# A change to a kernel

A Trainium2 kernel in raw Bass. Each change is traced through the code before it is run; then its result is given, and at the end why.

## The inputs

From the reference program:

~~~python
D_MODEL = 1024
BATCH = 1
SEQ = 512
DEPTH = 2
N_MIXERS = 2
RMS_EPS = 1e-6
L2_EPS = 1e-6
GDN_HEADS = 8
GDN_DK = 128
GDN_DV = 128
GDN_CONV = 4
GDN_CHUNK = 64
GDN_QK_WIDTH = GDN_HEADS * GDN_DK
GDN_V_WIDTH = GDN_HEADS * GDN_DV
GDN_IN_WIDTH = 2 * GDN_QK_WIDTH + 2 * GDN_V_WIDTH + 2 * GDN_HEADS
DIL_GROUPS = ((128, 1), (512, 4), (2048, 16))
N_DIL_GROUPS = 3
DIL_HEADS_PER_GROUP = 8
DIL_HEAD_DIM = 64
DIL_TOTAL_HEADS = N_DIL_GROUPS * DIL_HEADS_PER_GROUP
DIL_IN_WIDTH = 3 * DIL_TOTAL_HEADS * DIL_HEAD_DIM
DIL_OUT_WIDTH = DIL_HEADS_PER_GROUP * DIL_HEAD_DIM
ALIBI_MAX_BIAS = 8.0
FFN_HIDDEN = -(-8 * D_MODEL // (3 * 256)) * 256
GRID_W = 64
CTX_LEN = 256
N_MLA = (DEPTH + 1) // 2
N_HYENA = DEPTH // 2
MLA_HEADS = 16
QK_NOPE = 64
QK_ROPE = 32
QK_DIM = QK_NOPE + QK_ROPE
V_HEAD = 64
Q_LORA = 512
KV_LORA = 256
ROPE_THETA = 10000.0
Q_BLOCK = 128
HY_BANDS = 16
HY_POS_DIM = 1 + 2 * HY_BANDS
HY_FILTER_HIDDEN = 64
HY_DECAY_SLOW = math.log(100.0) / 1.5
def setup_inputs(seed=0):
    out = dict(first_inputs(seed))
    for name, value in second_inputs(seed + 1).items():
        if name != "x":
            out[name + "_2"] = value
    return out
def setup_inputs(seed=0):
    import zlib
    import numpy as np
    out = dict(_drawn_inputs(seed))
    spreads = {}
    factors = {'norm_mix': 3.857,
     'norm_ffn': 3.834,
     'gdn_norm_w': 6.998,
     'dil_q_norm': 8.0,
     'dil_k_norm': 8.0,
     'mla_g_q_2': 8.0,
     'mla_g_kv_2': 3.535,
     'hy_f_freq1_2': 3.749,
     'hy_f_freq2_2': 44.319,
     'hy_b_out_2': 157.681,
     'ffn_conv_b_2': 26.856,
     'norm_ffn_g_2': 8.0,
     'hy_b_in_2': 31.617,
     'hy_conv_b_2': 36.325,
     'hy_decay_2': 3.703}
    for name, (base, spread) in spreads.items():
        noise = np.random.default_rng([zlib.crc32(name.encode()), seed]).standard_normal(out[name].shape)
        drawn = base * np.exp(spread * noise) if base else spread * noise
        out[name] = jnp.asarray(drawn.astype(out[name].dtype))
    for name, factor in factors.items():
        out[name] = (out[name] * factor).astype(out[name].dtype)
    return out
~~~

## The kernel

This version passes the check below. Parts that the changes do not touch are left out, as marked.

~~~python
import concourse.bass as bass
from concourse import mybir
from concourse.alu_op_type import AluOpType as ALU
from contextlib import ExitStack
# ... lines 5 to 10 stand in the diff
T = 512
D = 1024
KD = D // P
TB = T // P
# ... lines 15 to 27 stand in the diff
        self.ring, self.segments, self.landed, self.used = ring, segments, landed, used
        self.start, self.previous, self.after, self.index = {}, [], [], {}
        n, last, count = 0, [None] * SLOTS, [0] * SLOTS
        self.segment_of = []
        for at, seg in enumerate(segments):
            self.start[seg.name] = n
# ... lines 34 to 40 stand in the diff
                self.after.append(count[s])
                self.segment_of.append(at)
                n += 1
        self.total, self.issued = n, 0
    def slot(self, j):
        return self.ring[:, j, :]
# ... lines 47 to 54 stand in the diff
            s = self.segments[self.segment_of[m]]
            v = m - self.start[s.name]
            self.load(sp, s, v // s.slots, v % s.slots, None)
            self.issued += 1
    def issue(self, sp, name):
        first, seg = self.start[name], self.segments[self.index[name]]
# ... lines 61 to 64 left out
        rounds = (n - u) // q
# ... lines 66 to 83 left out
            self.issued += 1
    def used_up(self, eng, name, u):
# ... lines 86 to 92 stand in the diff
        with eng.Fori(0, full) as i:
            for j in range(step):
# ... lines 95 to 100 left out
class Chain:
    def __init__(self, eng, sem):
        self.eng, self.sem, self.base, self.origin, self.k, self.per = eng, sem, 0, 0, 0, 0
    def unit(self, u, per):
        assert self.k == self.per, (self.k, self.per)
        self.origin, self.k, self.per = u * per + self.base, 0, per
    def begin(self):
        assert self.k == self.per
        self.origin, self.k, self.per = self.base, 0, 0
    def stop(self):
        self.base, self.k = self.base + self.k, 0
    def end(self, n):
        assert self.k == self.per, (self.k, self.per)
        self.base += n * self.per
        self.origin, self.k, self.per = self.base, 0, 0
    def __call__(self, ins):
        self.k += 1
        ins.then_inc(self.sem, 1)
        self.eng.wait_ge(self.sem, self.origin + self.k)
def bcast(ap, axis, n):
    v = ap.unsqueeze(axis)
    shape = list(v.shape)
    shape[axis] = n
    return v.to_broadcast(shape)
def network(nc, inp, const, out):
    with ExitStack() as ctx:
        def sb(name, shape):
            return ctx.enter_context(nc.sbuf_tensor(name, shape, F32))
        made = {}
        def sem(name):
            if name not in made:
                made[name] = nc.alloc_semaphore(name)
            return made[name]
# ... lines 134 to 138 left out
        xT = sb("xT", [P, KD, T])
        hT = sb("hT", [P, KD, T])
        ring = sb("ring", [P, SLOTS, SLOT])
        ident = sb("ident", [P, P])
        ones = sb("ones", [P, P])
        csilu = sb("csilu", [P, KD, 2])
        rstd = sb("rstd", [P, 2, T])
        psum = ctx.enter_context(nc.psum_tensor("psum", [P, 8, 512], F32))
        bank = [psum[:, b, :] for b in range(8)]
        placed, rows = {}, 0
# ... lines 149 to 187 left out
        cols = sb("cols", [P, groups * P, 1])
        def col(name, i=0):
            return cols[:, placed[name] + i, :]
        def cols2(name, at, n):
            return cols[:, placed[name] + at:placed[name] + at + n, 0]
        modc = sb("modc", [P, 2, 48, 2])
# ... lines 194 to 208 stand in the diff
            if len(shape) == 3:
                return v.rearrange("p (a b c) -> p a b c", b=shape[1], c=shape[2])
            return v
        dve_chain = Chain(nc.vector, sem("dve_chain"))
# ... lines 213 to 215 left out
        def base(name, n):
            b = counted.get(name, 0)
            counted[name] = b + n
            return b
        def view(pattern, **kw):
            return lambda s, a=0, b=None: s[:, a:b].rearrange(pattern, **kw)
# ... lines 222 to 240 stand in the diff
            vrows = take(groups, P)
            with nc.Block() as block:
                @block.sync
                def _(sp):
                    sp.dma_start(ident[:, :], const["ident"]).then_inc(sem("ident_in"), 16)
                    sp.dma_start(ones[:, :], const["ones"]).then_inc(sem("ident_in"), 16)
                    sp.dma_start(xtok, inp["x"].rearrange("b (c p) d -> p (b c) d", p=P)).then_inc(sem("x_in"), 16)
                    sp.wait_ge(sem("rows_clear"), 1)
                    for g, r, k, c, width, src in row_loads:
                        sp.dma_start(vrows[r:r + k, g, c:c + width], src).then_inc(sem("rows_in"), 16)
                    stream.prefetch(sp)
                @block.gpsimd
                def _(pool):
                    nc.gpsimd.memset(eps_col[:, :], EPS)
                    nc.gpsimd.memset(vrows, 0.0).then_inc(sem("rows_clear"), 1)
# ... lines 256 to 271 left out
                def _(dve):
                    for k in range(KD):
                        dve.wait_ge(sem("x_turned"), k + 1)
                        nc.vector.tensor_copy(xT[:, k, :], bank[k % 4]).then_inc(sem("x_evac"), 1)
                    for b in range(-(-groups // 4)):
                        n = min(4, groups - 4 * b)
                        dve.wait_ge(sem("rows_turned"), b + 1)
                        nc.vector.tensor_copy(cols[:, 4 * b * P:(4 * b + n) * P, 0], bank[4 + b][:, 0:n * P]).then_inc(sem("cols_ready"), 1)
        class Norm:
            def __init__(self, tag, src, dst, n, width, gains, shifts=None, tokens=T, b=7, r=0):
# ... lines 282 to 287 left out
                if shifts is not None:
                    self.scaled, self.c0 = sem("norm_scaled"), base("norm_scaled", n)
            def act(self, act, after=None):
                for k in range(self.n):
                    nc.scalar.activation(self.dst[:, k, :], self.src[:, k, :], ACT.Square).then_inc(self.squares, 1)
                act.wait_ge(self.summed, self.m0 + 1)
                if after is not None:
                    after.wait(act)
                nc.scalar.activation(rstd[:, self.r, 0:self.tokens], bank[self.b][:, 0:self.tokens], ACT.Sqrt,
                                     bias=eps_col[:, :], scale=1.0 / self.width).then_inc(self.rooted, 1)
                if self.shifts is not None:
                    for k in range(self.n):
                        act.wait_ge(self.scaled, self.c0 + k + 1)
                        nc.scalar.activation(self.dst[:, k, :], self.dst[:, k, :], ACT.Identity, bias=self.shifts(k),
                                             scale=self.gains(k)).then_inc(self.ready, 1)
            def pe(self, pe):
                for k in range(self.n):
                    pe.wait_ge(self.squares, self.s0 + k + 1)
                    m = nc.tensor.matmul(bank[self.b][:, 0:self.tokens], ones[:, :], self.dst[:, k, :], start=(k == 0), stop=(k == self.n - 1))
                m.then_inc(self.summed, 1)
            def dve(self, dve):
# ... lines 309 to 311 left out
                for k in range(self.n):
                    if self.shifts is None:
                        nc.vector.scalar_tensor_tensor(out=self.dst[:, k, :], in0=self.src[:, k, :], scalar=self.gains(k),
                                                       in1=rs, op0=ALU.mult, op1=ALU.mult).then_inc(self.ready, 1)
                    else:
# ... lines 317 to 396 stand in the diff
            norm = Norm("o", xT, hT, KD, D, lambda k: col("final_g", k)) if final else None
            src = hT if final else xT
            with nc.Block() as block:
                @block.sync
                def _(sp):
                    for c in range(TB):
                        sp.wait_ge(sem("y_evac"), 2 * (c + 1))
                        sp.dma_start(out[0, c * P:(c + 1) * P, :], ytok[:, c, :]).then_inc(sem("y_out"), 16)
                    sp.wait_ge(sem("y_out"), 16 * TB)
                @block.tensor
                def _(pe):
                    if final:
                        norm.pe(pe)
                        norm.wait(pe)
# ... lines 411 to 417 left out
                def _(act):
                    if final:
                        norm.act(act)
                @block.vector
                def _(dve):
                    if final:
                        dve_chain.begin()
                        norm.dve(dve)
                        dve_chain.stop()
# ... lines 427 to 468 stand in the diff
                return nc.vector.scalar_tensor_tensor(out=g, in0=modc[:, layer, 24 * kind + KD:24 * kind + 2 * KD, w], scalar=1.0,
                                                      in1=cols2(name, at, KD), op0=ALU.add, op1=ALU.mult)
# ... lines 471 to 566 stand in the diff
        def stage_mla():
            clear_arena()
# ... lines 569 to 620 left out
                    m.then_inc(sem("unit_done"), 1)
# ... lines 622 to 635 left out
                    m.then_inc(sem("unit_done"), 1)
# ... lines 637 to 726 left out
                def _(sp):
                    stream.issue(sp, "mla_heads")
# ... lines 729 to 749 left out
                        m.then_inc(sem("unit_done" if p else "k2_made"), 1)
# ... lines 751 to 874 left out
        def project(otok, oT, seg, gate, tiles=KD):
# ... lines 876 to 878 left out
                def _(sp):
                    stream.issue(sp, seg)
# ... lines 881 to 890 left out
                def _(dve):
                    for k in range(KD):
                        dve.wait_ge(sem("o_turned"), o0 + k + 1)
                        nc.vector.tensor_copy(oT[:, k, :], bank[k]).then_inc(sem("oT_evac"), 1)
                    add_projection(dve, seg, gate)
# ... lines 896 to 1003 left out
                def _(sp):
                    sp.dma_start(feats[0:33, :], const["hy_z"]).then_inc(sem("mlp_in"), 16)
                    sp.dma_start(w1[0:33, :], inp["hy_f_w1_2"][0]).then_inc(sem("mlp_in"), 16)
                    sp.dma_start(w2[0:64, :], inp["hy_f_w2_2"][0]).then_inc(sem("mlp_in"), 16)
                @block.tensor
                def _(pe):
                    pe.wait_ge(sem("mlp_in"), 48)
                    nc.tensor.matmul(bank[0][0:64, :], w1[0:33, :], feats[0:33, :], start=True, stop=True).then_inc(sem("mlp_made"), 1)
                    pe.wait_ge(sem("mlp_h"), 1)
                    nc.tensor.matmul(bank[1][0:64, :], w2[0:64, :], h1[0:64, :], start=True, stop=True).then_inc(sem("mlp_made"), 1)
# ... lines 1014 to 1038 left out
                def _(sp):
                    pass
# ... lines 1041 to 1045 left out
                            pe.wait_ge(sem("gated"), 4)
# ... lines 1047 to 1127 left out
                            nc.vector.tensor_tensor(vg[:, m, :], vg[:, m, :], x1[:, m, :], ALU.mult).then_inc(sem("gated"), 1)
# ... lines 1129 to 1132 left out
                def _(sp):
                    stream.issue(sp, "hy_out")
                @block.tensor
                def _(pe):
                    projection(pe, "hy_out", vg)
# ... lines 1138 to 1147 left out
        def stage_gdn():
# ... lines 1149 to 1163 left out
            CW = placed["gdn_conv"]
# ... lines 1165 to 1191 left out
                        def product(t, b):
                            for k in range(KD):
                                m = nc.tensor.matmul(bank[b], w[:, t, k, :], hT[:, k, :], start=(k == 0), stop=(k == KD - 1))
                            return m
# ... lines 1196 to 1206 left out
                        product(2, 5).then_inc(sem("unit_done"), 1)
# ... lines 1208 to 1286 left out
            def pair(b):
                return psum[:, b:b + 2, :].rearrange("p a (h t) -> p (a h) t", t=C)
# ... lines 1289 to 1472 left out
                def _(sp):
                    stream.issue(sp, "gdn_out")
# ... lines 1475 to 1509 left out
        DH, GROUPS, RES, PAIRS = 64, 3, 4, 4
        def stage_dilated():
# ... lines 1512 to 1524 left out
            B_S, B_T, B_O, B_P, B_X = 0, 2, 4, 5, 7
# ... lines 1526 to 1533 left out
            with nc.Block() as block:
# ... lines 1535 to 1550 left out
                        m.then_inc(sem("unit_done" if t % 3 == 2 else "dil_made"), 1)
# ... lines 1552 to 1686 left out
                def _(dve):
# ... lines 1688 to 1712 left out
                    def attend(hp, more):
                        for n in range(2 * RES):
# ... lines 1715 to 1717 left out
                            for a, b, s, d in ((0, T, bank[B_S], r * T), (T, T + P, bank[B_S + 1][:, 0:P], RES * T), (T + P, T + 2 * P, bank[B_S + 1][:, P:2 * P], RES * T + P)):
                                g = (a > 0) + (a > T)
                                ins = nc.vector.scalar_tensor_tensor(out=logits[:, a:b], in0=dist[:, d:d + b - a], scalar=slopes[:, hp, h * GROUPS + g:h * GROUPS + g + 1],
# ... lines 1721 to 1744 left out
            with nc.Block() as block:
                @block.sync
                def _(sp):
                    stream.issue(sp, "dil_out")
                @block.tensor
                def _(pe):
# ... lines 1751 to 1753 left out
                    for t in range(KD):
                        for k in range(PAIRS):
                            m = nc.tensor.matmul(bank[t], w[:, k, t * P:(t + 1) * P], oT[:, k, :], start=(k == 0), stop=(k == PAIRS - 1))
                        m.then_inc(sem("dil_out_ready" if t < KD - 1 else "unit_done"), 1)
                @block.vector
                def _(dve):
                    for t in range(KD):
                        if t < KD - 1:
                            dve.wait_ge(sem("dil_out_ready"), t + 1)
# ... lines 1763 to 1774 stand in the diff
                return lambda u: [(lambda s: s[:, 0:words].rearrange("p (k c) -> p k c", k=k), g)]
            segment(5, "mla_dq", 1, square_loads(inp["mla_w_dq_2"][0]))
# ... lines 1777 to 1794 left out
        def dilated_segments():
            g = inp["dil_w_in"][0].rearrange("(k p) (t g u c) -> u t g p k c", p=P, t=3, g=3, c=P)
            segment(3, "dil_in", 12, lambda r, j: [
                ((lambda s, n=n: s[:, n * D:(n + 1) * D].rearrange("p (k c) -> p k c", k=KD)), g[r, j, n]) for n in range(3)],
                slots=3, by_round=True)
# ... lines 1800 to 1815 stand in the diff
        stage_load()
        if on(1):
            before = list(made)
# ... lines 1819 to 1842 stand in the diff
    t = np.arange(T)
# ... lines 1844 to 1857 left out
    d0 = t4 - np.arange(T)[None, None, :]
    d0 = np.where((d0 >= 0) & (d0 <= 128), d0, far).astype(f).reshape(P, 4 * T)
# ... lines 1860 to 1897 left out
    arrays, inp, const = {}, {}, {}
# ... lines 1899 to 1901 left out
        inp[name] = nc.dram_tensor("in_" + name, a.shape, F32, kind="ExternalInput").ap()
# ... lines 1903 to 1909 left out
~~~

## The check

Each version is built for the chip and then run in the instruction-level simulator with its race detector on. The run must end, and the outputs must be finite and agree with the reference within bounds. A version can fail by a data race, a semaphore race, a deadlock, NaN or inf, wrong values, a read of memory that it has not written, or a refusal by the build. The simulator fills memory that was never written with NaN and refuses most reads of bytes that still belong to an earlier tile. The race detector takes semaphore waits and drains, with what follows from them, as order. Queue order serves between TensorE's matmuls and transposes, except in the row-tile case below; on another engine it does not order a compute instruction's write after an earlier compute instruction's read, whatever the distance. It also counts as data races, when nothing orders them, two engines on one PSUM bank and 32-partition quadrant, reads included; two matmuls from different row tiles of one tiling mode into one bank and quadrant; and two Pool instructions in which different Q7 cores both read or both write the same 16 partitions, the cores being counted from each operand's start partition. A wait on an engine's compute instruction covers its earlier compute instructions. Most reads of SBUF or PSUM bytes last written under another tensor's name are refused, padding included.

## Change 1, to the kernel above

~~~diff
--- before.py
+++ after.py
@@ -5,6 +5,7 @@
 import numpy as np
 START, STOP = 1, 8
 F32 = mybir.dt.float32
+F32R = mybir.dt.float32r
 ACT = mybir.ActivationFunctionType
 AX_X = mybir.AxisListType.X
 P = 128
@@ -15,13 +16,14 @@
 EPS = 1e-6
 FH = 2816
 FT = FH // P
+FTH = FT // 2
 GH = 8
 CTX = 256
 KEYS = CTX + T
 SLOTS, SLOT = 4, 4096
 class Segment:
-    def __init__(self, name, n, loads, slots=SLOTS, by_round=False):
-        self.name, self.n, self.slots = name, n, slots
+    def __init__(self, name, n, loads, slots=SLOTS, by_round=False, shift=0):
+        self.name, self.n, self.slots, self.shift = name, n, slots, shift
         self.loads = loads if by_round else (lambda r, j: loads(r * slots + j))
 class Stream:
     def __init__(self, ring, segments, landed, used):
@@ -34,7 +36,7 @@
             self.index[seg.name] = at
             seg.dmas = len(seg.loads(0, 0))
             for u in range(seg.n):
-                s = u % seg.slots
+                s = (u + seg.shift) % seg.slots
                 self.previous.append(last[s])
                 last[s] = n
                 count[s] += 16 * seg.dmas
@@ -47,8 +49,9 @@
     def load(self, sp, seg, r, j, previous):
         if previous is not None:
             sp.wait_ge(self.used, previous + 1)
+        slot = (j + seg.shift) % seg.slots
         for dst, src in seg.loads(r, j):
-            sp.dma_start(dst(self.slot(j)), src).then_inc(self.landed[j], 16)
+            sp.dma_start(dst(self.slot(slot)), src).then_inc(self.landed[slot], 16)
     def prefetch(self, sp):
         while self.issued < self.total and self.previous[self.issued] is None:
             m = self.issued
@@ -86,7 +89,7 @@
         eng.wait_ge(self.used, u + (self.start[name] + 1))
     def arrived(self, eng, name, i, j):
         seg, first = self.segments[self.index[name]], self.start[name]
-        eng.wait_ge(self.landed[j], i * (16 * seg.dmas) + self.after[first + j])
+        eng.wait_ge(self.landed[(j + seg.shift) % seg.slots], i * (16 * seg.dmas) + self.after[first + j])
 def rounds(eng, n, body, step=SLOTS):
     full = n // step
     if full >= 2:
@@ -194,15 +197,22 @@
         eps_col = sb("eps_col", [P, 1])
         gain = sb("gain", [P, 2 * KD, 1])
         arena_words = (nc.sbuf_bytes_remaining() if callable(nc.sbuf_bytes_remaining) else nc.sbuf_bytes_remaining) // 4 - 64
-        arena = sb("arena", [P, arena_words])
-        arena_use = [0]
-        def clear_arena():
+        arena, arena_use, stages = None, [0], [0]
+        owned = ctx.enter_context(ExitStack())
+        def clear_arena(*split):
+            nonlocal arena
+            owned.close()
+            stages[0] += 1
+            tensors = [owned.enter_context(nc.sbuf_tensor(f"{name}_{stages[0]}", shape, F32R)) for name, shape in split]
+            left = arena_words - sum(int(np.prod(shape[1:])) for _, shape in split)
+            arena = owned.enter_context(nc.sbuf_tensor(f"arena_{stages[0]}", [P, left], F32))
             arena_use[0] = 0
+            return tensors
         def take(*shape):
             n = int(np.prod(shape))
             a = arena_use[0]
             arena_use[0] += n
-            assert arena_use[0] <= arena_words, (arena_use, arena_words)
+            assert arena_use[0] <= arena.shape[1], (arena_use, arena.shape)
             v = arena[:, a:a + n]
             if len(shape) == 2:
                 return v.rearrange("p (a b) -> p a b", b=shape[1])
@@ -222,19 +232,17 @@
         def square_loads(w):
             g = w.rearrange("(k p) (u c) -> u p k c", p=P, c=4 * P)
             return lambda u: [(lambda s: s[:, 0:4096].rearrange("p (k c) -> p k c", k=KD), g[u])]
-        def pair_loads(w):
-            g = w.rearrange("(k p) (h u c) -> h u p k c", p=P, h=2, c=2 * P)
-            return lambda u: [
-                ((lambda s, h=h: s[:, 0:4096].rearrange("p (k h c) -> p k h c", k=KD, h=2)[:, :, h, :]), g[h, u])
-                for h in range(2)]
-        def down_loads(w):
-            g = w.rearrange("(k p) (u c) -> u p k c", p=P, c=P)
-            return lambda u: [(lambda s: s[:, 0:FT * P].rearrange("p (k c) -> p k c", k=FT), g[u])]
+        def tile_loads(w, half):
+            g = w.rearrange("(k p) (h u c) -> h u p k c", p=P, h=2, c=P)
+            return lambda r, j: [(lambda s: s[:, 0:D].rearrange("p (k c) -> p k c", k=KD), g[j % 2, r * 2 + (j // 2 + half * FTH)])]
+        def down_loads(w, half):
+            g = w.rearrange("(h k p) (u c) -> h u p k c", h=2, p=P, c=P)[half]
+            return lambda r, j: [(lambda s: s[:, 0:FTH * P].rearrange("p (k c) -> p k c", k=FTH), g[r * SLOTS + j])]
         segments = []
         segs_of = {}
-        def segment(stage, name, n, loads, slots=SLOTS, by_round=False):
+        def segment(stage, name, n, loads, slots=SLOTS, by_round=False, shift=0):
             if START <= stage <= STOP:
-                segments.append(Segment(name, n, loads, slots, by_round))
+                segments.append(Segment(name, n, loads, slots, by_round, shift))
         def stage_load():
             clear_arena()
             xtok = take(TB, D)
@@ -317,80 +325,6 @@
                         nc.vector.tensor_tensor(self.dst[:, k, :], self.src[:, k, :], rs, ALU.mult).then_inc(self.scaled, 1)
             def wait(self, eng, k=None):
                 eng.wait_ge(self.ready, self.r0 + (self.n if k is None else k + 1))
-        def stage_swiglu(layer):
-            clear_arena()
-            hid = take(FT, T)
-            silu = take(2, T)
-            seg_in, seg_out = f"swiglu_in{layer}", f"swiglu_out{layer}"
-            norm = Norm("f", xT, hT, KD, D, lambda k: col("norm_ffn", layer * KD + k))
-            n_in, n_out = FT // 2, KD
-            p0 = base("gate_ready", FT)
-            up0 = base("up_ready", FT // 2)
-            f0 = base("pair_free", FT + 4)
-            g0 = base("silu_ready", FT)
-            e0 = base("down_free", KD + 4)
-            with nc.Block() as block:
-                @block.sync
-                def _(sp):
-                    stream.issue(sp, seg_in)
-                    stream.issue(sp, seg_out)
-                @block.tensor
-                def _(pe):
-                    pe.sem_inc(sem("pair_free"), 4)
-                    pe.sem_inc(sem("down_free"), 4)
-                    norm.pe(pe)
-                    norm.wait(pe)
-                    def up(u, i, j):
-                        stream.arrived(pe, seg_in, i, j)
-                        w = stream.slot(j).rearrange("p (k h c) -> p k h c", k=KD, h=2)
-                        for p in range(2):
-                            pe.wait_ge(sem("pair_free"), u * 2 + (f0 + p + 1))
-                            for half in range(2):
-                                b = bank[(j % 2) * 4 + p * 2 + half]
-                                for k in range(KD):
-                                    m = nc.tensor.matmul(b, w[:, k, half, p * P:(p + 1) * P], hT[:, k, :], start=(k == 0), stop=(k == KD - 1))
-                                if half == 0:
-                                    m.then_inc(sem("gate_ready"), 1)
-                                elif p == 0:
-                                    m.then_inc(sem("up_ready"), 1)
-                        m.then_inc(sem("unit_done"), 1)
-                    rounds(pe, n_in, up)
-                    pe.wait_ge(sem("pair_free"), f0 + 4 + FT)
-                    def down(u, i, j):
-                        stream.arrived(pe, seg_out, i, j)
-                        pe.wait_ge(sem("down_free"), u + (e0 + 1))
-                        w = stream.slot(j)[:, 0:FT * P].rearrange("p (k c) -> p k c", k=FT)
-                        for k in range(FT):
-                            m = nc.tensor.matmul(bank[j], w[:, k, :], hid[:, k, :], start=(k == 0), stop=(k == FT - 1))
-                        m.then_inc(sem("unit_done"), 1)
-                    rounds(pe, n_out, down)
-                @block.scalar
-                def _(act):
-                    norm.act(act)
-                    def gate(u, i, j):
-                        for p in range(2):
-                            act.wait_ge(sem("gate_ready"), u * 2 + (p0 + p + 1))
-                            act.wait_ge(sem("pair_free"), u * 2 + (f0 + p + 3))
-                            nc.scalar.activation(silu[:, p, :], bank[(j % 2) * 4 + p * 2], ACT.Silu).then_inc(sem("silu_ready"), 1)
-                    rounds(act, n_in, gate)
-                @block.vector
-                def _(dve):
-                    dve_chain.begin()
-                    norm.dve(dve)
-                    dve_chain.stop()
-                    def product(u, i, j):
-                        for p in range(2):
-                            if p == 0:
-                                dve.wait_ge(sem("up_ready"), u + (up0 + 1))
-                            else:
-                                stream.used_up(dve, seg_in, u)
-                            dve.wait_ge(sem("silu_ready"), u * 2 + (g0 + p + 1))
-                            nc.vector.tensor_tensor(hid[:, u * 2 + p, :], silu[:, p, :], bank[(j % 2) * 4 + p * 2 + 1], ALU.mult).then_inc(sem("pair_free"), 1)
-                    rounds(dve, n_in, product)
-                    def residual(u, i, j):
-                        stream.used_up(dve, seg_out, u)
-                        nc.vector.tensor_tensor(xT[:, u, :], xT[:, u, :], bank[j], ALU.add).then_inc(sem("down_free"), 1)
-                    rounds(dve, n_out, residual)
         def stage_store(final):
             clear_arena()
             ytok = take(TB, D)
@@ -427,42 +361,6 @@
                     for n in range(2 * TB):
                         dve.wait_ge(sem("y_turned"), n + 1)
                         nc.vector.tensor_copy(ytok[:, n // 2, n % 2 * 512:(n % 2 + 1) * 512], bank[n]).then_inc(sem("y_evac"), 1)
-        def stage_modulation(layer):
-            seg = f"mod{layer}"
-            f0 = base("mod_free", 12 + SLOTS)
-            c0 = base("c_ready", 2)
-            with nc.Block() as block:
-                @block.sync
-                def _(sp):
-                    stream.issue(sp, seg)
-                @block.scalar
-                def _(act):
-                    nc.scalar.activation(csilu[:, :, 0], cols2("c", 0, KD), ACT.Silu).then_inc(sem("c_ready"), 1)
-                    nc.scalar.activation(csilu[:, :, 1], cols2("c_ctx", 0, KD), ACT.Silu).then_inc(sem("c_ready"), 1)
-                @block.tensor
-                def _(pe):
-                    pe.sem_inc(sem("mod_free"), SLOTS)
-                    pe.wait_ge(sem("c_ready"), c0 + 2)
-                    def unit(u, i, j):
-                        stream.arrived(pe, seg, i, j)
-                        pe.wait_ge(sem("mod_free"), u + (f0 + 1))
-                        w = stream.slot(j).rearrange("p (k c) -> p k c", k=KD)
-                        for t in range(4):
-                            for k in range(KD):
-                                m = nc.tensor.matmul(bank[j][:, 2 * t:2 * t + 2], w[:, k, t * P:(t + 1) * P], csilu[:, k, :], start=(k == 0), stop=(k == KD - 1))
-                        m.then_inc(sem("unit_done"), 1)
-                    rounds(pe, 12, unit)
-                @block.vector
-                def _(dve):
-                    tiles = modc[:, layer, :, :].rearrange("p (u t) w -> p u t w", t=4)
-                    a = placed["mod_b"] + layer * 48
-                    biases = cols[:, a:a + 48, :].rearrange("p (u t) w -> p u t w", t=4)
-                    def unit(u, i, j):
-                        stream.used_up(dve, seg, u)
-                        for w in range(2):
-                            ins = nc.vector.tensor_tensor(tiles[:, u, :, w], bank[j][:, 0:8].rearrange("p (t w) -> p t w", w=2)[:, :, w], biases[:, u, :, 0], ALU.add)
-                        ins.then_inc(sem("mod_free"), 1)
-                    rounds(dve, 12, unit)
         def modulated(layer, kind, w, name, at):
             g = gain[:, w * KD:(w + 1) * KD, 0]
             def prepare():
@@ -471,96 +369,253 @@
             return prepare, (lambda k: gain[:, w * KD + k, :]), (lambda k: modc[:, layer, 24 * kind + k, w:w + 1])
         def gate_of(layer, kind, u):
             return modc[:, layer, 24 * kind + 2 * KD + u, 0:1]
-        def stage_conv_ffn(layer):
-            clear_arena()
-            hid = take(FT, T)
-            value = take(2, T)
-            gated = take(2, T)
-            seg_in, seg_out = f"conv_in{layer}", f"conv_out{layer}"
-            prepare, gains, shifts = modulated(layer, 1, 0, "ffn_g", layer * KD)
-            norm = Norm("c", xT, hT, KD, D, gains, shifts)
-            n_in, n_out = FT // 2, KD
-            p0 = base("up_ready", n_in)
-            f0 = base("pair_free", FT + 4)
-            g0 = base("conv_done", FT)
-            s0 = base("silu_ready", FT)
-            u0 = base("silu_used", FT)
-            e0 = base("down_free", KD + 4)
+        class BackgroundModulation:
+            WIDTH = 2 * D
+            def __init__(self, layer, chunks):
+                self.layer, self.chunks, self.ctx = layer, chunks, layer == 0
+                self.sums = [ring[:, j, self.WIDTH:2 * self.WIDTH] for j in range(3)]
+                self.ctx_sums = ring[:, 3, self.WIDTH:2 * self.WIDTH]
+                self.l0 = [base(f"mod_landed{b}", 16 * 3 * KD // 2) for b in range(2)]
+                self.u0 = base("mod_used", 3 * KD + 1) + 1
+                self.z0, self.t0 = base("mod_cleared", 1), base("mod_columns", 1)
+            def pool(self, pool, chunks_free):
+                for j in range(4 if self.ctx else 3):
+                    ins = nc.gpsimd.memset(ring[:, j, self.WIDTH:2 * self.WIDTH], 0.0)
+                ins.then_inc(sem("mod_cleared"), 1)
+                chunks_free(pool)
+                w = inp["mod_w_2"][self.layer].rearrange("(k p) (b c) -> b k p c", p=P, b=3)
+                for n in range(3 * KD):
+                    if n >= 2:
+                        pool.wait_ge(sem("mod_used"), self.u0 + n - 1)
+                    pool.dma_start(self.chunks[:, n % 2, :], w[n // KD, n % KD]).then_inc(sem(f"mod_landed{n % 2}"), 16)
+            def act(self, act):
+                if self.layer == 0:
+                    nc.scalar.activation(csilu[:, :, 0], cols2("c", 0, KD), ACT.Silu).then_inc(sem("c_ready"), 1)
+                    nc.scalar.activation(csilu[:, :, 1], cols2("c_ctx", 0, KD), ACT.Silu).then_inc(sem("c_ready"), 1)
+            def begin(self, dve):
+                dve.wait_ge(sem("mod_cleared"), self.z0 + 1)
+                dve.wait_ge(sem("c_ready"), 2)
+                dve.sem_inc(sem("mod_used"), 1)
+            def add(self, dve, b, i, j, step):
+                k = i * step + j
+                dve.wait_ge(sem(f"mod_landed{j % 2}"), i * (8 * step) + (self.l0[j % 2] + 64 * b + 16 * (j // 2 + 1)))
+                dve.wait_ge(sem("mod_used"), k + (self.u0 + KD * b))
+                c = self.chunks[:, j % 2, :]
+                if self.ctx and b == 0:
+                    nc.vector.scalar_tensor_tensor(out=self.ctx_sums, in0=c, scalar=csilu[:, k, 1:2],
+                                                   in1=self.ctx_sums, op0=ALU.mult, op1=ALU.add)
+                nc.vector.scalar_tensor_tensor(out=self.sums[b], in0=c, scalar=csilu[:, k, 0:1], in1=self.sums[b],
+                                               op0=ALU.mult, op1=ALU.add).then_inc(sem("mod_used"), 1)
+            def pe(self, pe):
+                pe.wait_ge(sem("mod_used"), self.u0 + 3 * KD)
+                for v in range(2 if self.ctx else 1):
+                    for t in range(16 if v else 48):
+                        sums = self.ctx_sums if v else self.sums[t // 16]
+                        m = nc.tensor.matmul(bank[6 + v][:, 2 * t:2 * t + 2], sums[:, t % 16 * P:(t % 16 + 1) * P], ones[:, 0:2], start=True, stop=True)
+                m.then_inc(sem("mod_columns"), 1)
+            def dve(self, dve):
+                dve.wait_ge(sem("mod_columns"), self.t0 + 1)
+                for v, n in ((0, 48), (1, 16))[0:2 if self.ctx else 1]:
+                    nc.vector.tensor_tensor(modc[:, self.layer, 0:n, v], bank[6 + v][:, 0:2 * n].rearrange("p (t w) -> p t w", w=2)[:, :, 0],
+                                            cols2("mod_b", 48 * self.layer, n), ALU.add)
+        def stage_ffn(stage, layer, convolved=False):
+            hH, hL, hidH, hidL, wH, wL = clear_arena(
+                ("h_high", [P, KD, T]), ("h_low", [P, KD, T]), ("hid_high", [P, FTH, T]), ("hid_low", [P, FTH, T]),
+                ("w_high", [P, 2, FTH * P]), ("w_low", [P, 2, FTH * P]))
+            gated = hT[:, 0:2, :] if convolved else rstd
+            value = hT[:, 2:4, :]
+            mod = None
+            if not convolved and STOP >= 5:
+                mod = BackgroundModulation(layer, hT[:, :, :].rearrange("p (n k) t -> p n (k t)", n=2))
+            if convolved:
+                prepare, gains, shifts = modulated(layer, 1, 0, "ffn_g", layer * KD)
+                norm = Norm("c", xT, hT, KD, D, gains, shifts)
+            else:
+                norm = Norm("f", xT, hT, KD, D, lambda k: col("norm_ffn", layer * KD + k))
+            ins = [f"ffn{stage}_in{half}" for half in range(2)]
+            outs = [f"ffn{stage}_out{half}" for half in range(2)]
+            U, V = 2 * FTH, FTH
+            w0 = base("weight_high", 2 * (U + KD)), base("weight_low", 2 * (U + KD))
+            h0 = base("h_rounded", KD), base("h_split", KD)
+            g0 = base("gate_done", 2 * V)
+            s0 = base("silu_ready", 2 * V)
+            f0 = base("pair_free", 2 * V + 2)
+            r0 = base("hid_rounded", 2 * V)
+            e0 = base("hid_split", 2 * V + 2)
+            d0 = base("down_free", 2 * KD + 2)
             w_at = placed["ffn_conv_w"] + layer * 3 * 2 * FT
             b_at = placed["ffn_conv_b"] + layer * 2 * FT
+            def number(half, down=0):
+                return half * (U + KD) + down * U
+            def round_weights(act, name, n0, i, u):
+                words = D if name in ins else FTH * P
+                stream.arrived(act, name, i + u // 4, u % 4)
+                slot = (u + stream.segments[stream.index[name]].shift) % SLOTS
+                nc.scalar.copy(wH[:, slot % 2, 0:words], ring[:, slot, 0:words]).then_inc(sem("weight_high"), 1)
+            def split_weights(dve, name, n0, i, u):
+                words = D if name in ins else FTH * P
+                slot = (u + stream.segments[stream.index[name]].shift) % SLOTS
+                dve.wait_ge(sem("weight_high"), i * 4 + (w0[0] + n0 + u + 1))
+                nc.vector.tensor_tensor(wL[:, slot % 2, 0:words], ring[:, slot, 0:words], wH[:, slot % 2, 0:words].bitcast(F32),
+                                        ALU.subtract).then_inc(sem("weight_low"), 1)
+            def following(half, down, i, u):
+                n = U if not down else KD
+                if isinstance(i, int) and 4 * i + u + 2 >= n:
+                    left = 4 * i + u + 2 - n
+                    if down and half:
+                        return None
+                    return (ins[1], number(1), 0, left) if down else (outs[half], number(half, 1), 0, left)
+                return (outs if down else ins)[half], number(half, down), i, u + 2
+            def step(eng, half, down, i, u, split):
+                stream.used_up(eng, (outs if down else ins)[half], i * 4 + u)
+                nxt = following(half, down, i, u)
+                if nxt is not None:
+                    split(eng, *nxt)
+            def pairs(eng, body, last):
+                body(0, 0)
+                n = (V - 1 - last) // 2
+                with eng.Fori(0, n) as i:
+                    for p in (1, 2):
+                        body(i, p)
+                for p in range(last):
+                    body(0, 2 * n + 1 + p)
+            def passes(b, w, k, x_high, x_low, n):
+                a, z = wH[:, w, k * P:(k + 1) * P], wL[:, w, k * P:(k + 1) * P]
+                nc.tensor.matmul(b, a, x_high[:, k, :], start=(k == 0), stop=False)
+                nc.tensor.matmul(b, a, x_low[:, k, :], start=False, stop=False)
+                return nc.tensor.matmul(b, z, x_high[:, k, :], start=False, stop=(k == n - 1))
+            def hidden(t, i, p):
+                return t[:, i * 2 + p, :]
             with nc.Block() as block:
                 @block.sync
                 def _(sp):
-                    stream.issue(sp, seg_in)
-                    stream.issue(sp, seg_out)
+                    for half in range(2):
+                        stream.issue(sp, ins[half])
+                        stream.issue(sp, outs[half])
+                if mod is not None:
+                    @block.gpsimd
+                    def _(pool):
+                        mod.pool(pool, lambda eng: eng.wait_ge(sem("h_split"), h0[1] + KD))
                 @block.tensor
                 def _(pe):
-                    pe.sem_inc(sem("pair_free"), 4)
-                    pe.sem_inc(sem("down_free"), 4)
+                    pe.sem_inc(sem("pair_free"), 2)
+                    pe.sem_inc(sem("hid_split"), 2)
+                    pe.sem_inc(sem("down_free"), 2)
                     norm.pe(pe)
-                    norm.wait(pe)
-                    def up(u, i, j):
-                        stream.arrived(pe, seg_in, i, j)
-                        w = stream.slot(j).rearrange("p (k h c) -> p k h c", k=KD, h=2)
-                        for p in range(2):
-                            pe.wait_ge(sem("pair_free"), u * 2 + (f0 + p + 1))
-                            for half in range(2):
-                                b = bank[(j % 2) * 4 + p * 2 + half]
+                    def up(half, first):
+                        def pair(i, p):
+                            pe.wait_ge(sem("pair_free"), i * 2 + (f0 + half * V + p + 1))
+                            for h in range(2):
+                                u = 2 * p + h
+                                pe.wait_ge(sem("weight_low"), i * 4 + (w0[1] + number(half) + u + 1))
                                 for k in range(KD):
-                                    m = nc.tensor.matmul(b, w[:, k, half, p * P:(p + 1) * P], hT[:, k, :], start=(k == 0), stop=(k == KD - 1))
-                            if p == 0:
-                                m.then_inc(sem("up_ready"), 1)
-                        m.then_inc(sem("unit_done"), 1)
-                    rounds(pe, n_in, up)
-                    pe.wait_ge(sem("silu_used"), u0 + FT)
-                    def down(u, i, j):
-                        stream.arrived(pe, seg_out, i, j)
-                        pe.wait_ge(sem("down_free"), u + (e0 + 1))
-                        w = stream.slot(j)[:, 0:FT * P].rearrange("p (k c) -> p k c", k=FT)
-                        for k in range(FT):
-                            m = nc.tensor.matmul(bank[j], w[:, k, :], hid[:, k, :], start=(k == 0), stop=(k == FT - 1))
-                        m.then_inc(sem("unit_done"), 1)
-                    rounds(pe, n_out, down)
+                                    if first and isinstance(i, int) and u == 0:
+                                        pe.wait_ge(sem("h_split"), h0[1] + k + 1)
+                                    m = passes(bank[p % 2 * 2 + h], u % 2, k, hH, hL, KD)
+                                m.then_inc(sem("unit_done"), 1)
+                        pairs(pe, pair, 0)
+                    def down(half):
+                        pe.wait_ge(sem("hid_split"), e0 + 2 + half * V + V - 1)
+                        def unit(u, i, j):
+                            pe.wait_ge(sem("down_free"), u + (d0 + half * KD + 1))
+                            pe.wait_ge(sem("weight_low"), u + (w0[1] + number(half, 1) + 1))
+                            for k in range(FTH):
+                                if k == FTH - 1:
+                                    pe.wait_ge(sem("hid_split"), e0 + 2 + half * V + V)
+                                m = passes(bank[4 + j % 2], j % 2, k, hidH, hidL, FTH)
+                            m.then_inc(sem("unit_done"), 1)
+                        rounds(pe, KD, unit)
+                    up(0, True)
+                    down(0)
+                    up(1, False)
+                    if mod is not None:
+                        mod.pe(pe)
+                    down(1)
                 @block.scalar
                 def _(act):
+                    if mod is not None:
+                        mod.act(act)
+                    for u in range(2):
+                        round_weights(act, ins[0], 0, 0, u)
                     norm.act(act)
-                    def gate(u, i, j):
-                        for p in range(2):
-                            act.wait_ge(sem("conv_done"), u * 2 + (g0 + p + 1))
-                            nc.scalar.activation(gated[:, p, :], gated[:, p, :], ACT.Silu).then_inc(sem("silu_ready"), 1)
-                    rounds(act, n_in, gate)
+                    for k in range(KD):
+                        norm.wait(act, k)
+                        nc.scalar.copy(hH[:, k, :], hT[:, k, :]).then_inc(sem("h_rounded"), 1)
+                    if not convolved:
+                        act.wait_ge(sem("h_split"), h0[1] + KD)
+                    def up(half):
+                        def pair(i, p):
+                            step(act, half, 0, i, 2 * p, round_weights)
+                            g = gated[:, p % 2, :]
+                            if not convolved:
+                                act.wait_ge(sem("hid_split"), i * 2 + (e0 + half * V + p + 1))
+                                nc.scalar.activation(g, bank[p % 2 * 2], ACT.Silu).then_inc(sem("silu_ready"), 1)
+                            step(act, half, 0, i, 2 * p + 1, round_weights)
+                            if convolved:
+                                act.wait_ge(sem("gate_done"), i * 2 + (g0 + half * V + p + 1))
+                                nc.scalar.activation(g, g, ACT.Silu).then_inc(sem("silu_ready"), 1)
+                            act.wait_ge(sem("pair_free"), i * 2 + (f0 + 2 + half * V + p + 1))
+                            nc.scalar.copy(hidden(hidH, i, p), g).then_inc(sem("hid_rounded"), 1)
+                        pairs(act, pair, 2)
+                    for half in range(2):
+                        up(half)
+                        for u in range(KD):
+                            step(act, half, 1, 0, u, round_weights)
                 @block.vector
                 def _(dve):
                     dve_chain.begin()
-                    dve_chain(prepare())
+                    for u in range(2):
+                        split_weights(dve, ins[0], 0, 0, u)
+                    if convolved:
+                        dve_chain(prepare())
                     norm.dve(dve)
                     dve_chain.stop()
+                    for k in range(KD):
+                        dve.wait_ge(sem("h_rounded"), h0[0] + k + 1)
+                        nc.vector.tensor_tensor(hL[:, k, :], hT[:, k, :], hH[:, k, :].bitcast(F32), ALU.subtract).then_inc(sem("h_split"), 1)
+                    if mod is not None:
+                        mod.begin(dve)
                     def convolve(z, b, tile):
                         dve_chain(nc.vector.tensor_scalar(z, b, cols[:, tile + (w_at + 2 * FT), :], cols[:, tile + b_at, :], ALU.mult, ALU.add))
                         dve_chain(nc.vector.scalar_tensor_tensor(out=z[:, 1:T], in0=b[:, 0:T - 1], scalar=cols[:, tile + w_at, :],
                                                                  in1=z[:, 1:T], op0=ALU.mult, op1=ALU.add))
                         return nc.vector.scalar_tensor_tensor(out=z[:, 0:T - 1], in0=b[:, 1:T], scalar=cols[:, tile + (w_at + 4 * FT), :],
                                                               in1=z[:, 0:T - 1], op0=ALU.mult, op1=ALU.add)
-                    def unit(u, i, j):
-                        dve_chain.unit(u, 8)
-                        for p in range(2):
-                            if p == 0:
-                                dve.wait_ge(sem("up_ready"), u + (p0 + 1))
+                    def up(half):
+                        def pair(i, p):
+                            g, b = gated[:, p % 2, :], bank[p % 2 * 2 + 1]
+                            if convolved:
+                                dve_chain.unit(i * 2 + p, 5)
+                            step(dve, half, 0, i, 2 * p, split_weights)
+                            if convolved:
+                                dve_chain(convolve(value[:, p % 2, :], bank[p % 2 * 2], i * 2 + (half * V + p)))
+                            elif mod is not None and not isinstance(i, int):
+                                mod.add(dve, 2 * half, i, p - 1, 2)
+                            step(dve, half, 0, i, 2 * p + 1, split_weights)
+                            if convolved:
+                                convolve(g, b, i * 2 + (FT + half * V + p)).then_inc(sem("gate_done"), 1)
+                                b = value[:, p % 2, :]
+                            dve.wait_ge(sem("silu_ready"), i * 2 + (s0 + half * V + p + 1))
+                            nc.vector.tensor_tensor(g, g, b, ALU.mult).then_inc(sem("pair_free"), 1)
+                            dve.wait_ge(sem("hid_rounded"), i * 2 + (r0 + half * V + p + 1))
+                            nc.vector.tensor_tensor(hidden(hidL, i, p), g, hidden(hidH, i, p).bitcast(F32), ALU.subtract).then_inc(sem("hid_split"), 1)
+                        pairs(dve, pair, 2)
+                        if convolved:
+                            dve_chain.end(V)
+                    for half in range(2):
+                        up(half)
+                        for u in range(KD):
+                            step(dve, half, 1, 0, u, split_weights)
+                            if convolved:
+                                added = nc.vector.scalar_tensor_tensor(out=xT[:, u, :], in0=bank[4 + u % 2], scalar=gate_of(layer, 1, u), in1=xT[:, u, :],
+                                                                      op0=ALU.mult, op1=ALU.add)
                             else:
-                                stream.used_up(dve, seg_in, u)
-                            b = (j % 2) * 4 + p * 2
-                            convolve(gated[:, p, :], bank[b + 1], u * 2 + (p + FT)).then_inc(sem("conv_done"), 1)
-                            convolve(value[:, p, :], bank[b], u * 2 + p).then_inc(sem("pair_free"), 1)
-                            dve.wait_ge(sem("pair_free"), u * 2 + (f0 + p + 5))
-                            dve.wait_ge(sem("silu_ready"), u * 2 + (s0 + p + 1))
-                            nc.vector.tensor_tensor(hid[:, u * 2 + p, :], gated[:, p, :], value[:, p, :], ALU.mult).then_inc(sem("silu_used"), 1)
-                    rounds(dve, n_in, unit)
-                    dve_chain.end(n_in)
-                    def residual(u, i, j):
-                        stream.used_up(dve, seg_out, u)
-                        nc.vector.scalar_tensor_tensor(out=xT[:, u, :], in0=bank[j], scalar=gate_of(layer, 1, u), in1=xT[:, u, :],
-                                                       op0=ALU.mult, op1=ALU.add).then_inc(sem("down_free"), 1)
-                    rounds(dve, n_out, residual)
+                                added = nc.vector.tensor_tensor(xT[:, u, :], xT[:, u, :], bank[4 + u % 2], ALU.add)
+                            added.then_inc(sem("down_free"), 1)
+                            if mod is not None and half == 0:
+                                mod.add(dve, 1, 0, u, KD)
+                    if mod is not None:
+                        mod.dve(dve)
         HEADS, NOPE, ROPE, QK, VH = 16, 64, 32, 96, 64
         QL, KVL = 4, 2
         KB = KEYS // P
@@ -1763,12 +1818,11 @@
                         else:
                             stream.used_up(dve, "dil_out", 0)
                         nc.vector.tensor_tensor(xT[:, t, :], xT[:, t, :], bank[t], ALU.add)
-        def swiglu_segments(layer, stage):
-            segment(stage, f"swiglu_in{layer}", FT // 2, pair_loads(inp["ffn_w_in"][layer]))
-            segment(stage, f"swiglu_out{layer}", KD, down_loads(inp["ffn_w_out"][layer]))
-        def conv_segments(layer, stage):
-            segment(stage, f"conv_in{layer}", FT // 2, pair_loads(inp["ffn_w_up_2"][layer]))
-            segment(stage, f"conv_out{layer}", KD, down_loads(inp["ffn_w_down_2"][layer]))
+        def ffn_segments(layer, stage, w_in, w_out):
+            name = f"ffn{stage}"
+            for half in range(2):
+                segment(stage, f"{name}_in{half}", 2 * FTH, tile_loads(w_in, half), by_round=True, shift=2 * half)
+                segment(stage, f"{name}_out{half}", KD, down_loads(w_out, half), by_round=True, shift=2 - 2 * half)
         def mla_segments():
             def whole(w, words, k):
                 g = w.rearrange("(k p) c -> p k c", p=P)
@@ -1800,16 +1854,13 @@
             w = inp["dil_w_out"][0].rearrange("(k p) c -> p k c", p=P)
             segment(3, "dil_out", 1, lambda u: [(lambda s: s.rearrange("p (k c) -> p k c", k=4), w)])
         gdn_segments()
-        swiglu_segments(0, 2)
+        ffn_segments(0, 2, inp["ffn_w_in"][0], inp["ffn_w_out"][0])
         dilated_segments()
-        swiglu_segments(1, 4)
-        if STOP >= 5:
-            for layer in range(2):
-                segments.append(Segment(f"mod{layer}", 12, square_loads(inp["mod_w_2"][layer])))
+        ffn_segments(1, 4, inp["ffn_w_in"][1], inp["ffn_w_out"][1])
         mla_segments()
-        conv_segments(0, 6)
+        ffn_segments(0, 6, inp["ffn_w_up_2"][0], inp["ffn_w_down_2"][0])
         hyena_segments()
-        conv_segments(1, 8)
+        ffn_segments(1, 8, inp["ffn_w_up_2"][1], inp["ffn_w_down_2"][1])
         stream = Stream(ring, segments, [sem(f"weights_landed{j}") for j in range(SLOTS)], sem("unit_done"))
         def on(s):
             return START <= s <= STOP
@@ -1819,24 +1870,21 @@
             stage_gdn()
             retire(before)
         if on(2):
-            stage_swiglu(0)
+            stage_ffn(2, 0)
         if on(3):
             before = list(made)
             stage_dilated()
             retire(before)
         if on(4):
-            stage_swiglu(1)
-        if STOP >= 5:
-            stage_modulation(0)
-            stage_modulation(1)
+            stage_ffn(4, 1)
         if on(5):
             stage_mla()
         if on(6):
-            stage_conv_ffn(0)
+            stage_ffn(6, 0, convolved=True)
         if on(7):
             stage_hyena()
         if on(8):
-            stage_conv_ffn(1)
+            stage_ffn(8, 1, convolved=True)
         stage_store(STOP == 8)
 def constants():
     f = np.float32
~~~

### Trace

1. The hunks, in order.
- `F32R`, `FTH = 11`. `Segment.shift`; the slot is now `(u + shift) % slots` in `Stream`, `load` and `arrived`.
- The arena is re-created per stage, with optional F32R tensors.
- New `tile_loads` (1024 words) and `down_loads` (1408 words).
- `stage_swiglu`, `stage_modulation` and `stage_conv_ffn` go. `BackgroundModulation` comes (ring words 2048:4096, hT chunks, banks 6 and 7), with `stage_ffn` (banks 0 to 5, `wH/wL`, `hH/hL`, `hidH/hidL`).
- Segments and stage calls change to match.

2. Do the shifted slots stay aligned? in0 has 22 units at shift 0 and ends in slots 0, 1. out0 (shift 2) uses 2,3,0,1,2,3,0,1. in1 (shift 2) begins at 2 and ends at 3. out1 (shift 0) begins at 0. Inside the stage, after its first four units, `previous` is always m-4. `arrived` picks `landed[(j+shift)%4]` and `after[first+j]`, both counted on that slot. Lines 61 to 83 of `issue` are left out; `load` itself maps j.

3. Addresses. Unit 4r+j belongs to pair 2r+j//2 with h=j%2, which `g[j % 2, r * 2 + (j // 2 + half * FTH)]` gives. The down rows split as (h k p), k=11, and hidden tile half*11+k matches.

4. Weight copies. ACT rounds unit u+2 into `wH[slot%2]` after `used_up(u)`; DVE subtracts after `weight_high >= i*4+w0+n0+u+1`; PE waits `weight_low`. All shifts are even, so slot parity equals unit parity. Trips: pair 0 prepares units 2,3. `pairs(...,2)` has n=4, so the Fori reaches i=3,p=2: units 16,17, preparing 18,19. Pair 9 prepares 20,21. Pair 10 gets left=0,1 and prepares out units 0,1. Down units 6,7 prepare in1 units 0,1; in half 1 they return None. The count is 2*(22+8)=60. PE's `unit_done` follows its wait on `weight_low`, so ring reads by ACT and DVE end before a reload.

5. Could up deadlock? PE pair P needs `pair_free >= f0+P+1`; with two credits that means pairs through P-2 multiplied. Its weights come from the steps of pair P-1, which need units 2P-2 and 2P-1 done. ACT at P waits hid_split of P-2, then pair_free of P; DVE's multiply waits only silu_ready, posted earlier. PE down waits for 10 hidden tiles, then for the eleventh before k=10; DVE pair 10 needs nothing from down. No cycle. Could other increments meet the credit waits? DVE increments first depend on PE products issued after its `sem_inc`s, so no.

6. PSUM banks. Pair parity uses banks 0,1 or 2,3. ACT reads the gate bank after `used_up(2P)` while PE fills the next bank. Convolution reads both banks before the multiply posts pair_free. Down uses banks 4,5 with `down_free` credits. Three passes make one group: start on the first, stop on the last, and no other group is open in that bank.

7. hT reuse. In convolved stages DVE writes hT[:,0:4] after its own and ACT's reads of hT. Queue order would not do. But `step` waits for unit 0, and PE took `h_split` through KD before completing it. In the other stages `rstd` becomes the gate only after ACT's wait on `h_split` KD, and Pool's chunk DMAs wait for the same value. PE's norm reads precede rstd. Closed.

8. Reuse of `gated` and `value` on DVE. The subtract at P reads g and the convolution at P+2 rewrites it. Chained waits in P+1 are on later DVE instructions and cover that subtract. ACT's copy is covered by `hid_rounded`. For SiLU direct from PSUM, ACT waits `hid_split`. Multiply then subtract: hid_rounded follows ACT's wait on pair_free. Chain count per pair: 3+2=5, matching `unit(...,5)` and `end(V)`. hid writes in half 1 follow in1 units done, hence down(0) done on PE, where matmuls complete in order by the Trainium skill's TensorE page. xT[u] in half 1: PE's down_free wait needs at least 7+u finished, covering the half 0 write of u.

9. Modulation counts. `begin` brings mod_used to u0; 24 adds bring it to u0+24, PE's wait. Chunk n waits u0+n-1, i.e. chunk n-2 consumed. Landed: b=0, i=3, j=1 waits 48+16=64; b=1, u=7 waits 64+64=128; b=2 ends at 192, twelve DMAs of 16. Adds run in the Fori only (8 chunks), all of down(0), and the Fori again. Only one DMA per parity semaphore is in flight.

10. Does a stream load run over the sums? FFN loads stop at word 1408. Yet `dil_in` loads 3072 words and may be issued in stage 2. Its first units follow out1 units 4 to 6 in slots 0 to 2. PE issues `mod.pe` before `down(1)`, so those `unit_done` values follow the reads of the sums. mla_dq (4096 words) after stage 4 is the same. The memset comes after the earlier block, whose gdn_out or dil_out unit has been consumed. The ordering at a Block's end is what the unchanged stages rest on too, and its code is not printed.

11. Modulation values. Sums times ones gives the partition sum per column; tile 16b+t matches the 2048-wide split. Columns 0:48 are written, and context 0:16, which covers shift and scale of kind 0. The context reader in MLA is left out. Bank 7 was last used by the norm, whose reader is ordered before. c_ready reaches 2 in stage 2 and stays. Two-column matmuls are single groups, so bit clearing harms nothing.

12. Legality. F32R operands pair with F32R; ACT and DVE write them as rounded outputs, and high and cross terms keep nearly fp32 accuracy. `bitcast(F32)` serves the subtraction. One PSUM input per DVE instruction. Pool touches SBUF only. Fresh tensors are written before reads: only 0:words of wH/wL, all of hH/hL, eleven hid tiles.

13. Space. The split is 4096*2+5632*2+2816*2 = 25088 words. Printed residents are about 26080 words plus `cols`, against 53248 usable (208 KiB). `cols` has `groups*128` words with groups in left-out lines; about 7 or 8 groups leaves roughly 1,000 words or slightly more. The exact total cannot be formed.

14. Weighing. No certain fault was found. The remaining doubts are the tight space and the left-out helper lines. The riskiest new access is the ring's upper half beside the next stage's loads, closed by `mod.pe(pe)` standing before `down(1)`. The forecast is a pass.

Verdict before the run: it passes the check (chance of passing: 79 in 100).

### Result

The version deadlocked.

~~~text
DeadlockException: Deadlock detected!
simulate(): machine quiescent with 9 timeline(s) still parked — deadlock:
  Core 0: DVE waits for ACT, ACT waits for DVE.
  The program has branches, so an instruction said to be still to come may never run.
  Core 0: DVE is stuck at I-11087 (TensorTensor, kernel.py:599): silu_ready (Sem133) is 44 and must be >= 45. ACT I-10787 (Activation, kernel.py:556) would add 1, but ACT is stuck at it; 19 more instructions would add to it.
  Core 0: ACT is stuck at I-10787 (Activation, kernel.py:556): gate_done (Sem166) is 1 and must be >= 45. DVE I-11179 (TensorScalarPtr, kernel.py:582) would add 1, but comes 27 instructions after I-11087, where DVE is stuck; 18 more instructions would add to it.
  Core 0: PE is stuck at I-10161 (RegisterAlu, just before kernel.py:484): pair_free (Sem125) is 50 and must be >= 51. DVE I-11087 (TensorTensor, kernel.py:599) would add 1, but DVE is stuck at it; 20 more instructions would add to it.
  Core 0: PL is stuck at I-11694 (EventSemaphore): barrier_Pool_Activation_PE_DVE_SP_gather (Sem96) is 0 and must be >= 4. SP I-11691 (Drain, just before kernel.py:995) would add 1, but comes 66 instructions after I-15707, where SP is stuck; 27 more instructions would add to it.
  Core 0: SP is stuck at I-15707 (F
~~~

## Trying a fix

DVE waits at its multiply for `silu_ready` 45, at 44; ACT waits before the SiLU for `gate_done` 45, at 1. PE's `pair_free` 50 against 51 follows; the SP line is cut. Every `stage_ffn` runs the new `g0 = base("gate_done", 2 * V)`, which reserves 22, but only `if convolved` posts `gate_done`. Stages 2 and 4 thus reserve 44 and add none. In stage 6, pair 0 posts the 1, while ACT asks for 44 + 1. DVE cannot post more before its multiply. `silu_ready` really was posted 2 * 22 = 44 times, so its base is right. The repair must reserve only what is posted, so it belongs at the reservation; the wait is right. The other `stage_ffn` counters are posted in both forms, and the modulation's are reserved only where `mod` exists.

~~~diff
--- before.py
+++ after.py
@@ -438,5 +438,5 @@
             w0 = base("weight_high", 2 * (U + KD)), base("weight_low", 2 * (U + KD))
             h0 = base("h_rounded", KD), base("h_split", KD)
-            g0 = base("gate_done", 2 * V)
+            g0 = base("gate_done", 2 * V if convolved else 0)
             s0 = base("silu_ready", 2 * V)
             f0 = base("pair_free", 2 * V + 2)
~~~

`g0` becomes 0 in stage 6 and 22 in stage 8, matching 22 posts per convolved stage, so pair 0 waits for 1 and gets it. DVE waits for each SiLU before the next pair, so no later post can overtake ACT's wait. No space or instruction is added. The remaining risk is what the deadlock hid: the convolved pairs' reuse of `hT`, the chain counts, hyena, stage 8 and the final values. Recounting those printed lines shows no fault. Chance of passing: 85 in 100.

The patched version passed the check.

The pass confirms the cause and shows that no second fault stood behind the deadlock in this check; the patched version was not run on a chip. The single hunk was tested alone. It cures the fault: the reservation now equals the increments, the wait itself is untouched, and no order is added. Nothing of the change is given up, no overlap is lost, and the printed lines show no other place to mend.

## Why change 1 failed

The rule comes from the code: `base` returns the sum of all earlier reservations under a name, so each reservation must be matched by as many increments before a later stage waits.

Before the change the two forms of the stage were separate functions. `stage_swiglu` reserved and posted `gate_ready`, while `stage_conv_ffn` alone reserved and posted `conv_done`. No call could reserve increments that its own form did not make.

A chip would hang as well (not run): the wait is on a semaphore value that no instruction can supply, which the Trainium skill's page on debugging hangs lists as an unsatisfiable wait.

The trace in hindsight. Step 5 is false for stage 6, where "posted earlier" and "No cycle" do not hold with the base of 44. It asked "Could up deadlock?" and answered with "DVE's multiply waits only silu_ready, posted earlier". In a convolved stage `silu_ready` itself follows ACT's wait on `gate_done`, which no step quoted. Its account of ACT waiting on `hid_split` likewise holds only under `if not convolved:`.

Quoting that wait would not have been enough. With a right base the order inside the stage has no cycle, as the patched version shows. The step also had to put numbers into the bases across stages 2, 4, 6 and 8. Step 9 counted increments against the reservation for modulation, but no step did so for `g0`. The calls `stage_ffn(2, 0)` and `stage_ffn(4, 1)`, set beside the `if convolved:` around the increment, decide the case. Step 14's "No certain fault was found" inherits the gap.

To carry over. Where two stages are merged behind a flag and waits use running bases, count for each semaphore the increments made in each mode against the amount reserved, then evaluate the first wait of the later mode with real numbers.
